# A change to a kernel

A Trainium2 kernel in raw Bass. Each change is traced through the code before it is run; then its result is given, and at the end why.

## The inputs

From the reference program:

~~~python
D_MODEL = 1024
BATCH = 1
SEQ = 512
DEPTH = 2
GRID_W = 64
CTX_LEN = 256
N_EVEN = (DEPTH + 1) // 2
N_ODD = DEPTH // 2
EPS = 1e-6
NA_HEADS = 8
NA_HEAD_DIM = 64
D_A = NA_HEADS * NA_HEAD_DIM
NA_WIN_H_MAX = 8
NA_WIN_W = 16
D_B = 512
CONV_WIDTH = 31
D_IN_AB = 3 * D_A + 2 * D_B
ML_HEADS = 8
ML_QK_DIM = 64
ML_V_DIM = 128
D_CQK = ML_HEADS * ML_QK_DIM
D_CV = ML_HEADS * ML_V_DIM
ML_SHORT_CONV = 5
ML_CHUNK = 128
D_IN_C = 2 * D_CQK + 2 * D_CV + 4 * ML_HEADS
ROPE_BASE = 10000.0
D_FF = ((math.ceil(8 * D_MODEL / 3) + 255) // 256) * 256
kernel_name = 'hybrid_na_conformer_mlstm_dit_block'
_drawn_inputs = setup_inputs
def setup_inputs(seed: int = 0) -> dict:
    key = jax.random.key(seed)
    ks = iter(jax.random.split(key, 40))
    nrm = lambda shape, s: jax.random.normal(next(ks), shape, jnp.float32) * s
    D = D_MODEL
    inp = {}
    inp['x'] = nrm((BATCH, SEQ, D), 1.0)
    inp['c'] = nrm((BATCH, D), 1.0)
    inp['ctx'] = nrm((BATCH, CTX_LEN, D), 1.0)
    inp['c_ctx'] = nrm((D,), 1.0)
    inp['ada_w'] = nrm((DEPTH, D, 6 * D), 0.5 * D ** -0.5)
    inp['ada_b'] = nrm((DEPTH, 6 * D), 0.02)
    inp['norm_mix_g'] = 1.0 + nrm((DEPTH, D), 0.02)
    inp['norm_ffn_g'] = 1.0 + nrm((DEPTH, D), 0.02)
    inp['ffn_w_gate'] = nrm((DEPTH, D, D_FF), D ** -0.5)
    inp['ffn_w_up'] = nrm((DEPTH, D, D_FF), D ** -0.5)
    inp['ffn_w_down'] = nrm((DEPTH, D_FF, D), D_FF ** -0.5)
    inp['ab_w_in'] = nrm((N_EVEN, D, D_IN_AB), D ** -0.5)
    inp['na_q_norm_g'] = 1.0 + nrm((N_EVEN, NA_HEAD_DIM), 0.02)
    inp['na_k_norm_g'] = 1.0 + nrm((N_EVEN, NA_HEAD_DIM), 0.02)
    inp['na_rpb'] = nrm((N_EVEN, NA_HEADS, 2 * NA_WIN_H_MAX - 1, 2 * NA_WIN_W - 1), 0.1)
    inp['conv_w'] = nrm((N_EVEN, CONV_WIDTH, D_B), CONV_WIDTH ** -0.5)
    inp['conv_b'] = nrm((N_EVEN, D_B), 0.02)
    inp['conv_ln_g'] = 1.0 + nrm((N_EVEN, D_B), 0.02)
    inp['conv_ln_b'] = nrm((N_EVEN, D_B), 0.02)
    inp['ab_w_out'] = nrm((N_EVEN, D_A + D_B, D), (D_A + D_B) ** -0.5)
    inp['ml_w_in'] = nrm((N_ODD, D, D_IN_C), D ** -0.5)
    inp['ml_conv_w'] = nrm((N_ODD, ML_SHORT_CONV, 2 * D_CQK), ML_SHORT_CONV ** -0.5)
    inp['ml_conv_b'] = nrm((N_ODD, 2 * D_CQK), 0.02)
    inp['ml_gate_b'] = jnp.concatenate([nrm((N_ODD, 2 * ML_HEADS), 0.1),
                                        3.0 + nrm((N_ODD, 2 * ML_HEADS), 0.5)], axis=-1)
    inp['ml_norm_g'] = 1.0 + nrm((N_ODD, D_CV), 0.02)
    inp['ml_w_out'] = nrm((N_ODD, D_CV, D), D_CV ** -0.5)
    return inp
def setup_inputs(seed=0):
    import zlib
    import numpy as np
    out = dict(_drawn_inputs(seed))
    spreads = {}
    factors = {'norm_mix_g': 8.0,
     'norm_ffn_g': 6.523,
     'na_q_norm_g': 8.0,
     'na_k_norm_g': 8.0,
     'na_rpb': 8.0,
     'conv_b': 8.0,
     'conv_ln_g': 24.254,
     'conv_ln_b': 25.829,
     'ml_conv_b': 64.0,
     'ml_norm_g': 64.0}
    for name, (base, spread) in spreads.items():
        noise = np.random.default_rng([zlib.crc32(name.encode()), seed]).standard_normal(out[name].shape)
        drawn = base * np.exp(spread * noise) if base else spread * noise
        out[name] = __import__('jax').numpy.asarray(drawn.astype(out[name].dtype))
    for name, factor in factors.items():
        out[name] = (out[name] * factor).astype(out[name].dtype)
    return out
~~~

## The kernel

This version passes the check below. Parts that the changes do not touch are left out, as marked.

~~~python
import concourse.bass as bass
from concourse import mybir
from contextlib import ExitStack
import numpy as np
D = 1024
KT = D // 128
LAT, CTX = 512, 256
T = LAT + CTX
F = 2816
FT = F // 128
GD_END = 59
GROUPS = ((0, 8), (8, 8), (16, 6))
GRID = 64
ROWS = LAT // GRID
WIN = 16
TAPS = 31
# ... lines 17 to 19 left out
CH = LAT // 128
NC = T // 128
R_V = 0
R_AB = R_V + 4
# ... lines 24 to 30 left out
SM = {}
# ... lines 32 to 46 left out
KB_OFF = (0, 64, 192, 320, 448)
VSLOT = {1: 0, 2: 1, 3: 2, 5: 3, 6: 4, 0: 5, 4: 6}
VPIECES = ((1, 64, 128), (2, 192, 128), (3, 320, 128), (5, 512, 128), (6, 640, 128), (0, 0, 64), (4, 448, 64))
def key_blocks(t):
    out = [(5, 0, 128), (6, 128, 128)]
    if t < 4:
        n0 = 64 if t == 0 else 128
# ... lines 54 to 75 stand in the diff
    f32, f32r = mybir.dt.float32, mybir.dt.float32r
    ACT, ALU, AX = mybir.ActivationFunctionType, mybir.AluOpType, mybir.AxisListType
    ctx = ExitStack()
    with ctx:
        def sb(name, shape, dt=f32):
            return ctx.enter_context(nc.sbuf_tensor(name, shape, dt))
        def sem(name):
            return ctx.enter_context(nc.semaphore(name))
        X = sb("X", [128, KT, T])
# ... lines 85 to 90 left out
        raw = sb("raw", [128, 2, 1024])
# ... lines 92 to 100 left out
        PS = ctx.enter_context(nc.psum_tensor("PS", [128, 8, 512], f32))
        PSf = PS[:, :, :].rearrange("p b n -> p (b n)")
        G = [PSf[:, 0:1024], PSf[:, 1024:2048]]
        x_spill = nc.dram_tensor("x_spill", (128, KT, LAT), f32, kind="Internal").ap()
        def cn(name):
            return const[:, CN[name][0]:CN[name][1]]
        def sm(name, i, n=1):
            return small[:, SM[name][0] + i:SM[name][0] + i + n]
        ident, flip, ones = cn("ident"), cn("flip"), cn("ones")
        Xf = X[:, :, :].rearrange("p k t -> p (k t)")
        def carve(base, at, *shape):
            n = int(np.prod(shape))
            v = base[:, at:at + n]
            if len(shape) == 2:
                v = v.rearrange("p (a b) -> p a b", a=shape[0])
            if len(shape) == 3:
                v = v.rearrange("p (a b c) -> p a b c", a=shape[0], b=shape[1])
            if len(shape) == 4:
                v = v.rearrange("p (a b c d) -> p a b c d", a=shape[0], b=shape[1], c=shape[2])
            return v, at + n
        ring, at = carve(scr, 0, 2, T)
        ring0 = adaw[:, :, :].rearrange("p a n -> p (a n)")[:, 0:2 * T].rearrange("p (a n) -> p a n", a=2)
        nacc, at = carve(scr, 9216, T)
        nrs, at = carve(scr, at, T)
        assert at <= NSCR
        sg, at = carve(scr, 0, T)
        ftmp, at = carve(scr, at, T)
        adaf, at = carve(scr, 2048, 4, 1024)
        adr_f, at = carve(scr, at, 512)
        adr_0 = scr[:, 8192:9216].rearrange("p (a n) -> p a n", a=2)
        SPAN = LAT + CTX + 30
# ... lines 132 to 152 stand in the diff
        qBs, at = carve(scr, at, 2, T)
        kBs, at = carve(scr, at, 2, T)
        Pb, at = carve(scr, at, 2, 2, 512)
        PTs, at = carve(scr, at, 2, 512)
        atmp, at = carve(scr, at, 16)
        assert at <= NSCR, at
        BX = (0, 448, 960)
        lnt, at = carve(h_early[:, 0], 0, 4, T)
        lnm, at = carve(h_early[:, 0], at, T)
        lno, _ = carve(h_early[:, 1], 0, 2, T)
        hsum, at = carve(Xf, 0, CH, 8, 128)
        kw, at = carve(Xf, at, 2, NC, 128)
        assert at <= KT * T
        vaug, at = carve(scr, 0, 2, NC, 129)
        qpad, at = carve(scr, at, LAT + 4)
        kpad, at = carve(scr, at, LAT + CTX + 8)
        ks, at = carve(scr, at, LAT + 4 + CTX)
        qr, at = carve(scr, at, LAT)
        kr, at = carve(scr, at, LAT)
        mt, at = carve(scr, at, LAT)
        Sst, at = carve(scr, at, 2, 6, 129)
        Eb, at = carve(scr, at, LAT)
        qs, _ = carve(scr, at, LAT)
        Pm, at = carve(scr, at, 2, LAT)
        vt1, _ = carve(scr, at, T)
        qi, at = carve(scr, at, 2, LAT)
        kqm, at = carve(scr, at, LAT)
        ib, at = carve(scr, at, LAT)
        rsel, at = carve(scr, at, LAT)
        nga, at = carve(scr, at, 96)
        assert at <= NSCR, at
        adf = adaw[:, :, :].rearrange("p a n -> p (a n)")
        gall, at = carve(adf, 0, NC, 32)
        lf, at = carve(adf, at, 2, NC, 8)
        bb, at = carve(adf, at, 2, 96)
        ga, at = carve(adf, at, 96)
        gM, at = carve(adf, at, 96)
        gcm, at = carve(adf, at, 2, 48)
        mB, at = carve(adf, at, 96)
        mA, at = carve(adf, at, 96)
        ge, at = carve(adf, at, 3, 96)
        rcol, at = carve(adf, at, 96)
        arow, at = carve(adf, at, 2, 128)
        cmrow, at = carve(adf, at, 2, 128)
        mx48, at = carve(adf, at, 2)
        dM, at = carve(adf, at, 2, 48)
        dcomb, at = carve(adf, at, 2, 6)
        den, at = carve(adf, at, 2, CH)
        ssq, at = carve(adf, at, 2, CH)
        gb, at = carve(adf, at, 32)
        assert at <= 2048, at
        nrow = arow
        eps, qg8 = sb("eps", [128, 1]), sb("qg8", [128, 1])
        wg_raw = Eb[:, 0:256]
        wg_hi, wg_lo = (v[:, 0, 0:256].rearrange("p (k n) -> p k n", k=KT) for v in (c_hi, c_lo))
        s_raw = [sem("raw0_loaded"), sem("raw1_loaded")]
        s_hi, s_lo, s_gemm = sem("w_hi_ready"), sem("w_lo_ready"), sem("product_done")
        s_gf = [sem("psum0_free"), sem("psum1_free")]
# ... lines 211 to 216 left out
        s_sz, s_adr, s_ads = sem("cond_zeroed"), sem("ada_rows_copied"), sem("ada_sums_done")
# ... lines 218 to 221 left out
        s_braw, s_vX, s_v = sem("bias_loaded"), sem("v_transposed"), sem("v_ready")
        s_zero, s_bx, s_pool = sem("zeroed"), sem("bias_masked"), sem("pool_step")
        s_sq, s_ss, s_ln, s_rs = sem("qk_square"), sem("qk_sum"), sem("qk_log"), sem("qk_rstd")
        s_S, s_neg, s_E, s_Pn = sem("scores_ready"), sem("neg_max_ready"), sem("exp_ready"), sem("probs_ready")
# ... lines 226 to 232 stand in the diff
        s_rel = sem('relu_done')
        s_PTa, s_rr = sem("probsT_full_ready"), sem("rsum_inverse")
# ... lines 235 to 252 left out
        def _(sp):
            trig = CN["cos"][0]
            scr_w = scr[:, 0:8192].rearrange("p (a n) -> p a n", a=8)
            sp.dma_start(small[:], A["small"]).then_inc(s_small, 16)
            for i in range(4):
                sp.dma_start(X[:, 2 * i:2 * i + 2], A["xT"][:, 2 * i:2 * i + 2]).then_inc(s_xp[i], 16)
            sp.dma_start(const[:, 0:trig], A["const"][:, 0:trig]).then_inc(s_const, 16)
            for i in range(4):
                if i >= 2:
                    sp.wait_ge(s_adm, 4 * (i - 1))
                for c in range(2):
                    to = 4 * (i % 2) + 2 * c
                    src = A["ada"][8 * c + 2 * i:8 * c + 2 * i + 2].rearrange("a p n -> p a n")
# ... lines 266 to 272 stand in the diff
                sp.dma_start(raw[:, p % 2], A["w"][AB_ROWS[p]]).then_inc(s_raw[p % 2], 16)
            with sp.Fori(10, NR // 2) as i:
                r = sp.snap(2 * i)
                for j in range(2):
                    src = A["w"][bass.ds(sp.snap(r + j), 1)].rearrange("a p n -> p (a n)")
                    sp.wait_ge(s_lo, r + (j - 1))
                    sp.dma_start(raw[:, j], src).then_inc(s_raw[j], 16)
        @block.gpsimd
        def _(pool):
# ... lines 282 to 284 left out
            for c in range(16):
                src = bass.AP(A["rpb"].tensor, 7 * 384 + 7 * 48 + 15 - c, [[384, 8], [-48, 64], [1, 32]])
# ... lines 287 to 289 left out
            def masks(hp):
                if hp:
                    pool.wait_ge(s_mx, 8 * hp)
                for h in range(2):
                    H, b = 2 * hp + h, bx[h]
                    for kind, first, k0, k1, kb0, kn, keep in (
                            (0, 256, 8, 16, 8, 8, "low"), (0, 320, 16, 24, 16, 16, None), (0, 320, 24, 32, 16, 16, "high"),
                            (1, 256, 0, 16, 0, 16, "low"), (1, 384, 16, 32, 16, 16, "high"),
                            (2, 256, 0, 8, 0, 16, "low"), (2, 256, 8, 16, 0, 16, None), (2, 384, 16, 24, 16, 8, "high")):
                        dst = b[:, BX[kind] + first:BX[kind] + first + 8 * kn].rearrange("p (a k) -> p a k", a=8)
                        dst = dst[:, :, k0 - kb0:k1 - kb0]
                        src = braw[:, :, H, k0:k1]
                        if keep is None:
                            i = nc.gpsimd.tensor_copy(dst, src)
                        elif keep == "low":
                            i = nc.gpsimd.affine_select(out=dst, in_=src, compare_op=ALU.is_ge, fill=-BIG, base=8 * k0 + 7,
                                                        pattern=[[0, 8], [8, k1 - k0]], channel_multiplier=-1)
                        else:
# ... lines 308 to 342 stand in the diff
                if n:
                    pool.wait_ge(s_R, n)
                row = nrow[0:48, d, None, :].to_broadcast([48, CH, 128])
                pick = ident[0:48, H:32:8][:, :, None].to_broadcast([48, CH, 128])
                nc.gpsimd.tensor_tensor(rsel[0:48].rearrange("p (c i) -> p c i", c=CH), row, pick, ALU.mult)\
                    .then_inc(s_rs2, 1)
        def split_hi(act, half, j, first=False):
            act.wait_ge(s_raw[j], 16 * half + 16)
            if not first:
                act.wait_ge(s_gemm, 2 * half + (j - 1))
# ... lines 353 to 357 left out
        def product(pe, half, j, m_hi, m_lo, cols, k_tiles=KT, first=False, part=None):
            k0, k1 = part or (0, k_tiles)
# ... lines 360 to 370 left out
            if k1 == k_tiles:
                last.then_inc(s_gemm, 1)
        BOTH = ((0, LAT), (LAT, T))
        ONLY = ((0, LAT),)
# ... lines 375 to 381 stand in the diff
        ADQ = PSf[:, 5 * 512:5 * 512 + 8]
        LAY_COLS = (BOTH, ONLY)
        SH1, SC1, G1, SH2, SC2, G2 = (8 * i for i in range(6))
        NORM_SH = (SH1, SH2, 48 + SH1, 48 + SH2)
# ... lines 386 to 393 left out
        def attn_views(c, U):
            hp, t = U // 6, U % 6
            if t < 4:
                dst = c[:, hp, 0:LAT].rearrange("p (r t c) -> p t c r", r=ROWS, t=4)[:, t]
                return dst, OT[U].rearrange("p (c r) -> p c r", c=16)
            return c[:, hp, LAT + 128 * (t - 4):LAT + 128 * (t - 3)], OT[U]
        def keys(U):
            return 256 + sum(b[2] for b in key_blocks(U % 6)[2:])
# ... lines 402 to 414 stand in the diff
            def ada_load(a):
                if a >= 18:
                    act.wait_ge(s_adm, a - 1)
                act.dma_start(adaw[:, a % 2], A["ada"][a]).then_inc(s_adl[a % 2], 16)
            def norm_square(w, k):
# ... lines 420 to 422 left out
                dst = nacc if k == 0 else norm_ring(w)[:, k % 2]
                nc.scalar.activation(dst[:, 0:cols], X[:, k, 0:cols], ACT.Square).then_inc(s_nsq, 1)
# ... lines 425 to 534 left out
            norm_hi(0, 7)
# ... lines 536 to 566 stand in the diff
                    c0 = (0, 8, 24, 40, 56)[b]
                    nc.scalar.activation(kB[:, KB_OFF[b]:KB_OFF[b] + 8 * n].rearrange("p (a c) -> p a c", a=ROWS),
                                         gr[:, :, c0:c0 + n], ACT.Copy)
# ... lines 570 to 594 stand in the diff
                if U % 6 >= 4 and U >= 2:
                    act.wait_ge(s_Tr, U - 1)
                for h in (1, 0):
                    dst = Pb[:, U % 2, h, 0:nk]
                    src = dst if U % 6 < 4 else PS[:, 4 + h, 0:256]
                    nc.scalar.activation(dst, src, ACT.Exp, bias=tmp(1, U, h), accum_out=tmp(2, U, h)).then_inc(s_E, 1)
            def probs_out(U):
                act.wait_ge(s_Tr, U + 1)
# ... lines 603 to 610 left out
            def attn_hi(U):
                act.wait_ge(s_O, U + 1)
                dst, src = attn_views(c_hi, U)
                nc.scalar.activation(dst, src, ACT.Copy).then_inc(s_ahi, 1)
            def ada_round(r):
                for a in (16 + 2 * r, 17 + 2 * r):
                    ada_load(a)
            def ada_rows_out(r):
                act.wait_ge(s_adm, 16 + 2 * r + 2)
                if r:
# ... lines 621 to 658 stand in the diff
                    probs_out(U)
                if U + 1 < NU:
# ... lines 661 to 696 stand in the diff
                    nc.scalar.activation(lnm, lnm, ACT.Exp, scale=-0.5).then_inc(s_lna, 1)
            nc.scalar.preload_act_table(ACT.Silu)
            for i in range(4):
# ... lines 700 to 702 left out
                nc.scalar.activation(lno[:, i % 2], lnt[:, i], ACT.Silu, scale=sm("ln_g", i), bias=sm("ln_b", i)).then_inc(s_lna, 1)
                act.wait_ge(s_lna, 2 * i + 3)
                nc.scalar.activation(c_hi[:, 4 + i], lno[:, i % 2], ACT.Copy).then_inc(s_lna, 1)
# ... lines 706 to 799 left out
        def _(dve):
# ... lines 801 to 935 left out
                norm_lo(0, 2 * n + 1)
# ... lines 937 to 976 stand in the diff
                V.scalar_tensor_tensor(out=dst, in0=dst, scalar=gn, in1=sq, op0=ALU.mult, op1=ALU.mult).then_inc(s_sc, 1)
            def biased_max(U):
                hp, t, nk = U // 6, U % 6, keys(U)
                dve.wait_ge(s_S, U + 1)
                if t < 4:
                    dve.wait_ge(s_bx, 16 * hp + 16)
                    if U >= 2:
                        dve.wait_ge(s_Tr, U - 1)
                    kind = (0, 1, 1, 2)[t]
                    for h in (1, 0):
                        V.tensor_tensor_reduce(out=Pb[:, U % 2, h, 0:nk], in0=PS[:, 4 + h, 0:nk],
                                               in1=bx[h][:, BX[kind]:BX[kind] + nk], scale=1.0, scalar=-3e38,
                                               op0=ALU.add, op1=ALU.max, accum_out=tmp(0, U, h)).then_inc(s_mx, 1)
                    dve.wait_ge(s_mx, biased_count(U))
                    V.tensor_scalar(tmp(1, U), tmp(0, U), -1.0, None, ALU.mult).then_inc(s_neg, 1)
                else:
# ... lines 993 to 1005 stand in the diff
                hi, _ = attn_views(c_hi, U)
                V.tensor_tensor(dst, src, hi.bitcast(f32), ALU.subtract).then_inc(s_alo, 1)
            def ln_centre(i):
                for y, m in ((convy[i][:, 0:LAT], PSf[:, 0:LAT]), (convy[i][:, 542:798], PSf[:, LAT:T])):
# ... lines 1010 to 1080 stand in the diff
            dve.wait_ge(s_lnd, 16)
# ... lines 1082 to 1167 left out
            def finish(n):
                hp, h, d = n // 4, n % 4 // 2, n % 2
                H = 2 * hp + h
# ... lines 1171 to 1302 left out
        def _(pe):
# ... lines 1304 to 1394 left out
            for n in range(4):
                pe.wait_ge(s_ada0[n], 32)
                if n >= 2:
                    pe.wait_ge(s_adr, n - 1)
# ... lines 1399 to 1404 left out
                pe.wait_ge(s_adr, n + 1)
                ada_sums(adr_0[:, n % 2], ADP[n])
                if n:
# ... lines 1408 to 1419 stand in the diff
                            last = MM(dst[:, a:b], w[:, p % 2, k], m[:, k, a:b],
                                      start=(k == 0 and n == 0), stop=(k == KT - 1 and n == 2))
                if k1 == KT:
                    last.then_inc(s_gemm, 1)
# ... lines 1424 to 1430 stand in the diff
                q, k = qBs[:, hp % 2], kBs[:, hp % 2]
                if t == 0:
                    pe.wait_ge(s_sc, 2 * hp + 2)
                if U:
                    if (U - 1) % 6 < 4:
                        pe.wait_ge(s_mx, biased_count(U - 1))
                    else:
                        pe.wait_ge(s_E, 2 * U)
                heads = (slice(0, 64), slice(64, 128))
                for h, hr in enumerate(heads):
                    last = MM(PS[:, 4 + h, 0:CTX], q[hr, 128 * t:128 * t + 128], k[hr, LAT:T], start=True, stop=True)
                if t < 4:
                    k0, k1 = KB_OFF[t], (KB_OFF + (LAT,))[t + 2]
                    for h, hr in enumerate(heads):
                        last = MM(PS[:, 4 + h, 256:256 + k1 - k0], q[hr, 128 * t:128 * t + 128], k[hr, k0:k1],
                                  start=True, stop=True)
                last.then_inc(s_S, 1)
            def transpose_probs(U):
                for h in (1, 0):
                    if U and h:
                        pe.wait_ge(s_PT, U)
                        pe.wait_ge(s_mod, 3 + min(U, ADA_R + 1))
                    elif U and U <= TAIL:
# ... lines 1454 to 1466 stand in the diff
                        f = 128 * hp + 64 * h
# ... lines 1468 to 1507 stand in the diff
                        for a, b in BOTH:
                            last = MM(PSf[:, a:b], ones, lnt[:, i, a:b], start=(i == 0), stop=(i == 3))
                    last.then_inc(s_lns, 1)
                part = slot_part(2 * U)
                if part:
                    ab_product(*part)
                attend(U)
                if 1 <= U <= ADA_R:
# ... lines 1516 to 1523 stand in the diff
                part = slot_part(2 * U + 1)
                if part:
                    ab_product(*part)
# ... lines 1527 to 1719 left out
    arrays, A = {}, {}
# ... lines 1721 to 1723 left out
        A[name] = nc.dram_tensor(f"in_{name}", a.shape, mybir.dt.from_np(a.dtype), kind="ExternalInput").ap()
# ... lines 1725 to 1729 left out
~~~

## The check

Each version is built for the chip and then run in the instruction-level simulator with its race detector on. The run must end, and the outputs must be finite and agree with the reference within bounds. A version can fail by a data race, a semaphore race, a deadlock, NaN or inf, wrong values, a read of memory that it has not written, or a refusal by the build. The simulator fills memory that was never written with NaN and refuses most reads of bytes that still belong to an earlier tile.

## Change 1, to the kernel above

~~~diff
--- before.py
+++ after.py
@@ -54,22 +54,22 @@
         n1 = 64 if t == 3 else 128
         out += sorted([(t, 256, n0), (t + 1, 256 + n0, n1)], key=lambda b: -b[2])
     return out
-AB_ORDER = tuple((kind, hp) for hp, kinds in ((0, "guqk"), (1, "gu"), (1, "qk"), (2, "gu"), (2, "qk"), (3, "gu"), (3, "qk"))
-                 for kind in kinds)
-AB_ROWS = tuple(range(4)) + tuple(R_AB + 4 * hp + "qkug".index(kind) for kind, hp in AB_ORDER)
+AB = tuple((x[0], int(x[1])) for x in "g0 u0 g1 u1 V0 q0 k0 g2 u2 V1 q1 k1 g3 u3 q2 k2 V2 q3 k3 V3".split())
+AB_P = {x: p for p, x in enumerate(AB)}
+AB_ROWS = tuple(R_V + hp if kind == "V" else R_AB + 4 * hp + "qkug".index(kind) for kind, hp in AB)
 PRE = 10
 NU = 24
-POOL_TAPS = (13, 13, 13, 9)
-DVE_TAPS = tuple(TAPS - n for n in POOL_TAPS)
-DVE_DONE = tuple(sum(DVE_TAPS[:i + 1]) for i in range(4))
-POOL_DONE = tuple(sum(2 * n - 1 for n in POOL_TAPS[:i + 1]) for i in range(4))
 SLOT_K = ((0, 3), (3, 6), (6, 8))
-Q_END = {1: 1, 7: 2, 13: 3}
-G_END = {4: 2, 10: 3}
 ADA_R = 16
 TAIL = 17
 def slot_part(s):
     return (PRE + s // 3, *SLOT_K[s % 3]) if s < 30 else None
+def ended(s):
+    return PRE + s // 3 if 0 <= s < 30 and s % 3 == 2 else None
+def finished(U):
+    return ended(2 * U), ended(2 * U - 1), ended(2 * U - 2), ended(2 * U - 3)
+def kind_of(p):
+    return AB[p] if p is not None else (None, None)
 def biased_count(U):
     return 8 * (U // 6) + 2 * min(U % 6 + 1, 4)
 def program(nc, A, out):
@@ -132,21 +132,20 @@
         glu0, at = carve(Xf, 0, SPAN + 30)
         glu1, at = carve(Xf, at, SPAN + 30)
         braw, at = carve(Xf, at, ROWS, 8, 32)
-        y2, at = carve(Xf, at, SPAN)
-        ptmp, at = carve(Xf, at, SPAN)
+        vT, at = carve(Xf, at, T)
+        adr_m, at = carve(Xf, at, 256)
         sq, at = carve(Xf, at, T)
         assert at <= KT * T
         glus = (glu0, glu1)
         c_up, c_dn = c_early[:, 0, 4 * T:8 * T], c_early[:, 1, 4 * T:8 * T]
         convy012, at = carve(c_dn, 0, 3, SPAN)
-        adr_m, at = carve(c_dn, at, 256)
+        dg, at = carve(c_dn, at, 2, 2, 128)
         assert at <= 4 * T
         bx1, at = carve(c_up, 0, 448 + 512 + 448)
         sgm, at = carve(c_up, at, T)
         convy3, _ = carve(c_up, 4 * T - SPAN, SPAN)
         assert at <= 4 * T - SPAN
         convy = [convy012[:, 0], convy012[:, 1], convy012[:, 2], convy3]
-        vT = convy3[:, 0:T]
         Vt, at = carve(scr, 0, 7, 512)
         bx0, at = carve(scr, at, 448 + 512 + 448)
         bx = (bx0, bx1)
@@ -226,7 +225,7 @@
         s_mx = sem("max_ready")
         s_Tr, s_PT, s_O, s_ahi, s_alo = (sem("probs_transposed"), sem("probsT_ready"), sem("attn_done"),
                                          sem("attn_hi_ready"), sem("attn_lo_ready"))
-        s_conv, s_pc, s_mrg = sem("conv_step"), sem("pool_conv_step"), sem("conv_merged")
+        s_conv = sem("conv_step")
         s_sc, s_sg = sem("qk_scaled"), sem("gate_sigmoid")
         s_lns, s_lnp, s_lna, s_lnd, s_cat = sem("ln_stat_done"), sem("ln_act"), sem("ln_rstd"), sem("ln_step"), sem("cat_ready")
         s_q8, s_eps, s_xpart = sem("gain_scaled"), sem("eps_set"), sem("x_latent_updated")
@@ -266,7 +265,7 @@
                     sp.dma_start(scr_w[:, to:to + 2], src).then_inc(s_ada0[i], 16)
                 if i == 0:
                     for r in range(2):
-                        sp.dma_start(raw[:, r], A["w"][r]).then_inc(s_raw[r], 16)
+                        sp.dma_start(raw[:, r], A["w"][AB_ROWS[r]]).then_inc(s_raw[r], 16)
             sp.dma_start(const[:, trig:NCN], A["const"][:, trig:NCN]).then_inc(s_const, 16)
             for p in range(2, 20):
                 sp.wait_ge(s_lo, p - 1)
@@ -308,35 +307,8 @@
                             i = nc.gpsimd.affine_select(out=dst, in_=src, compare_op=ALU.is_ge, fill=-BIG, base=120 - 8 * k0,
                                                         pattern=[[0, 8], [-8, k1 - k0]], channel_multiplier=1)
                         i.then_inc(s_bx, 1)
-            steps = [0]
-            def pool_conv(i, j0, j1):
-                src = glus[i % 2]
-                for j in range(j0, j1):
-                    tap = DVE_TAPS[i] + j
-                    w = sm("conv_w", TAPS * i + tap)
-                    if j == 0:
-                        pool.wait_ge(s_gf[1], (3, 5, 7, 9)[i])
-                        if i:
-                            pool.wait_ge(s_mrg, i)
-                        nc.gpsimd.tensor_tensor(y2, src[:, tap:tap + SPAN], w.to_broadcast([128, SPAN]), ALU.mult).then_inc(s_pc, 1)
-                        steps[0] += 1
-                        continue
-                    pool.wait_ge(s_pc, steps[0])
-                    nc.gpsimd.tensor_tensor(ptmp, src[:, tap:tap + SPAN], w.to_broadcast([128, SPAN]), ALU.mult).then_inc(s_pc, 1)
-                    pool.wait_ge(s_pc, steps[0] + 1)
-                    nc.gpsimd.tensor_tensor(y2, y2, ptmp, ALU.add).then_inc(s_pc, 1)
-                    steps[0] += 2
-            masks(0)
-            pool_conv(0, 0, POOL_TAPS[0])
-            pool_conv(1, 0, 6)
-            masks(1)
-            pool_conv(1, 6, POOL_TAPS[1])
-            pool_conv(2, 0, 4)
-            masks(2)
-            pool_conv(2, 4, POOL_TAPS[2])
-            pool_conv(3, 0, 4)
-            masks(3)
-            pool_conv(3, 4, POOL_TAPS[3])
+            for hp in range(4):
+                masks(hp)
             pool.wait_ge(s_g2, GD_END)
             for n in range(16):
                 H, d = n // 2, n % 2
@@ -375,7 +347,14 @@
         SSA = PSf[:, 2048:2048 + T]
         SSB = PSf[:, 3072:3072 + T]
         SSR = PSf[:, 1024:1024 + T]
-        AB_DST = {0: PSf[:, 0:T], 1: SSR, 2: SSB, 3: PSf[:, 0:T], 4: SSR, 5: SSB, 6: PSf[:, 0:T], 7: SSR, 8: SSB, 9: PSf[:, 0:T]}
+        def ab_dst(p):
+            return (PSf[:, 0:T], SSR, SSB)[p % 3] if p < PRE else PSf[:, 0:T]
+        def evicted(engine, p):
+            engine.wait_ge(s_gf[p % 2], p // 2 + 1)
+        def evicting(engine, p):
+            engine.wait_ge(s_gemm, p + 1)
+            if p >= 2:
+                engine.wait_ge(s_gf[p % 2], p // 2)
         OT = [PS[:, 6 if U < TAIL or U == NU - 1 else 2 + U % 2, 0:128] for U in range(NU)]
         ADP = [PSf[:, (4 + n % 2) * 512 + 8 * n:(4 + n % 2) * 512 + 8 * n + 8] for n in range(4)]
         ADM = PS[:, 7, 0:4]
@@ -402,13 +381,13 @@
         def tmp(n, U, h=None):
             at = 4 * n + 2 * (U % 2)
             return atmp[:, at:at + 2] if h is None else atmp[:, at + h:at + h + 1]
+        def v_base(i):
+            return 2048 if i == 0 else 1024
         def transpose_v(pe, i):
-            if i:
-                pe.wait_ge(s_v, 2 * i)
-            pe.wait_ge(s_gf[i % 2], i // 2 + 1)
+            evicted(pe, AB_P["V", i])
             for b, c, size in VPIECES:
-                s = VSLOT[b]
-                last = nc.tensor.transpose(PSf[0:size, 2048 + 128 * s:2176 + 128 * s], vT[:, c:c + size], ident)
+                at = v_base(i) + 128 * VSLOT[b]
+                last = nc.tensor.transpose(PSf[0:size, at:at + 128], vT[:, c:c + size], ident)
             last.then_inc(s_vX, 1)
         @block.scalar
         def _(act):
@@ -536,31 +515,30 @@
             def split_next(p):
                 split_hi(act, p // 2, p % 2)
             def v_out(i):
-                act.wait_ge(s_gemm, i + 1)
+                p = AB_P["V", i]
+                evicting(act, p)
                 if i:
                     act.wait_ge(s_vX, i)
-                g = AB_DST[i]
+                g = ab_dst(p)
                 gr = g[:, 0:LAT].rearrange("p (a c) -> p a c", a=ROWS)
                 nc.scalar.activation(vT[:, 0:64].rearrange("p (a c) -> p a c", a=8), gr[:, :, 0:8], ACT.Copy)
                 for b in range(3):
                     nc.scalar.activation(vT[:, 64 + 128 * b:192 + 128 * b].rearrange("p (a c) -> p a c", a=8),
                                          gr[:, :, 8 + 16 * b:24 + 16 * b], ACT.Copy)
                 nc.scalar.activation(vT[:, 448:512].rearrange("p (a c) -> p a c", a=8), gr[:, :, 56:64], ACT.Copy)
-                nc.scalar.activation(vT[:, LAT:T], g[:, LAT:T], ACT.Copy).then_inc(s_gf[i % 2], 1)
+                nc.scalar.activation(vT[:, LAT:T], g[:, LAT:T], ACT.Copy).then_inc(s_gf[p % 2], 1)
             def q_out(p, hp):
-                g, qB = AB_DST[p if p < PRE else 0], qBs[:, hp % 2]
-                act.wait_ge(s_gemm, p + 1)
-                act.wait_ge(s_gf[p % 2], p // 2)
+                g, qB = ab_dst(p), qBs[:, hp % 2]
+                evicting(act, p)
                 if hp >= 2:
                     act.wait_ge(s_S, 6 * hp - 6)
                 nc.scalar.activation(qB[:, 0:LAT].rearrange("p (c a) -> p a c", a=ROWS),
                                      g[:, 0:LAT].rearrange("p (a c) -> p a c", a=ROWS), ACT.Copy)
                 nc.scalar.activation(qB[:, LAT:T], g[:, LAT:T], ACT.Copy).then_inc(s_gf[p % 2], 1)
             def k_out(p, hp):
-                g, kB = AB_DST[p if p < PRE else 0], kBs[:, hp % 2]
+                g, kB = ab_dst(p), kBs[:, hp % 2]
                 gr = g[:, 0:LAT].rearrange("p (a c) -> p a c", a=ROWS)
-                act.wait_ge(s_gemm, p + 1)
-                act.wait_ge(s_gf[p % 2], p // 2)
+                evicting(act, p)
                 if hp >= 2:
                     act.wait_ge(s_S, 6 * hp - 6)
                 for b, n in enumerate((8, 16, 16, 16, 8)):
@@ -570,25 +548,34 @@
                 nc.scalar.activation(kB[:, LAT:T], g[:, LAT:T], ACT.Copy).then_inc(s_gf[p % 2], 1)
             def qk_square(p, m):
                 src = (qBs, kBs)[m % 2][:, m // 2 % 2]
-                act.wait_ge(s_gf[p % 2], p // 2 + 1)
+                evicted(act, p)
                 if m:
                     act.wait_ge(s_sc, m)
                 nc.scalar.activation(sq, src, ACT.Square).then_inc(s_sq, 1)
             def qk_rstd(m):
                 act.wait_ge(s_ss, m + 1)
-                nc.scalar.activation(sq, SSA if m == 0 else SSR, ACT.Ln, scale=1.0 / 64, bias=eps[:]).then_inc(s_ln, 1)
+                nc.scalar.activation(sq, SSA if m < 2 else SSR, ACT.Ln, scale=1.0 / 64, bias=eps[:]).then_inc(s_ln, 1)
                 act.wait_ge(s_ln, m + 1)
                 nc.scalar.activation(sq, sq, ACT.Exp, scale=-0.5).then_inc(s_rs, 1)
             def g_out(p, hp):
-                act.wait_ge(s_gemm, p + 1)
-                act.wait_ge(s_gf[p % 2], p // 2)
+                evicting(act, p)
                 if hp:
-                    act.wait_ge(s_gf[1], 2 * hp + 1)
-                nc.scalar.activation(sgm, AB_DST[p if p < PRE else 0], ACT.Copy).then_inc(s_gf[p % 2], 1)
+                    evicted(act, AB_P["u", hp - 1])
+                nc.scalar.activation(sgm, ab_dst(p), ACT.Copy).then_inc(s_gf[p % 2], 1)
             def g_sigmoid(p):
-                act.wait_ge(s_gf[p % 2], p // 2 + 1)
+                evicted(act, p)
                 nc.scalar.activation(sgm, sgm, ACT.Sigmoid).then_inc(s_sg, 1)
                 nc.scalar.preload_act_table_set(LOG_EXP)
+            def ab_out(p):
+                kind, hp = kind_of(p)
+                if kind in ("q", "k", "g"):
+                    {"q": q_out, "k": k_out, "g": g_out}[kind](p, hp)
+                if kind == "V":
+                    v_out(hp)
+            def ab_square(p):
+                kind, hp = kind_of(p)
+                if kind in ("q", "k"):
+                    qk_square(p, 2 * hp + (kind == "k"))
             def exponentials(U):
                 act.wait_ge(s_neg, U + 1)
                 nk = keys(U)
@@ -621,38 +608,34 @@
                     act.wait_ge(s_ads, 4 + r)
                 nc.scalar.activation(adr_m, PS[:, 3, 256:512], ACT.Copy).then_inc(s_adr, 1)
             split_next(2)
+            ab_out(0)
+            g_sigmoid(0)
             split_next(3)
-            v_out(0)
             split_next(4)
-            v_out(1)
+            ab_out(2)
+            g_sigmoid(2)
             split_next(5)
-            v_out(2)
             split_next(6)
-            g_out(4, 0)
-            g_sigmoid(4)
-            v_out(3)
+            ab_out(4)
+            ada_round(0)
             split_next(7)
-            ada_round(0)
+            ab_out(5)
+            qk_square(5, 0)
+            qk_rstd(0)
             split_next(8)
-            q_out(6, 0)
-            qk_square(6, 0)
-            qk_rstd(0)
+            ab_out(6)
+            qk_square(6, 1)
             split_next(9)
-            k_out(7, 0)
-            qk_square(7, 1)
+            ab_out(7)
+            qk_rstd(1)
+            g_sigmoid(7)
             split_next(10)
-            g_out(8, 1)
-            g_sigmoid(8)
-            qk_rstd(1)
-            split_next(11)
             exponentials(0)
             for U in range(NU):
-                w_b = (2 * U - 1) // 3 if U and (2 * U - 1) % 3 == 2 and U <= 15 else None
-                w_a = 2 * U // 3 if 2 * U % 3 == 2 and U <= 14 else None
-                q1 = Q_END.get(U - 1)
-                k1, k2 = Q_END.get(U - 2), Q_END.get(U - 3)
-                if k1:
-                    k_out(PRE + w_b, k1)
+                a, b, a1, b2 = finished(U)
+                if U == 0:
+                    v_out(1)
+                ab_out(b)
                 if 1 <= U <= ADA_R:
                     ada_rows_out(U - 1)
                 if U <= 15:
@@ -661,36 +644,37 @@
                     exponentials(U + 1)
                 if U > 15:
                     probs_out(U)
-                if k1:
-                    qk_square(PRE + w_b, 2 * k1 + 1)
-                if q1:
-                    qk_rstd(2 * q1)
-                if k2:
-                    qk_rstd(2 * k2 + 1)
-                if w_b is not None:
-                    split_next(PRE + 2 + w_b)
-                if U - 1 in G_END:
-                    g_sigmoid(PRE + 2 * (U - 1) // 3)
-                if U in Q_END:
-                    q_out(PRE + w_a, Q_END[U])
-                    qk_square(PRE + w_a, 2 * Q_END[U])
-                if U in G_END:
-                    g_out(PRE + w_a, G_END[U])
-                if U in (18, 19):
-                    for i in range(2 * U - 36, 2 * U - 34):
+                ab_square(b)
+                for p in (a1, b2):
+                    kind, hp = kind_of(p)
+                    if kind in ("q", "k"):
+                        qk_rstd(2 * hp + (kind == "k"))
+                if U == 0:
+                    split_next(11)
+                if b is not None:
+                    split_next(b + 2)
+                if kind_of(a1)[0] == "g":
+                    g_sigmoid(a1)
+                ab_out(a)
+                ab_square(a)
+                if U in (16, 17):
+                    for i in range(2 * U - 32, 2 * U - 30):
                         act.wait_ge(s_lnd, 2 * i + 2)
                         nc.scalar.activation(lnt[:, i, 0:LAT], convy[i][:, 0:LAT], ACT.Square).then_inc(s_lnp, 1)
                         nc.scalar.activation(lnt[:, i, LAT:T], convy[i][:, 542:798], ACT.Square).then_inc(s_lnp, 1)
                 attn_hi(U)
-                if w_a is not None:
-                    split_next(PRE + 2 + w_a)
+                if a is not None:
+                    split_next(a + 2)
                 if U + 1 < ADA_R:
                     ada_round(U + 1)
                 if U == 19:
-                    act.wait_ge(s_mrg, 4)
+                    act.wait_ge(s_conv, 4 * TAPS)
                     act.wait_ge(s_sc, 8)
+                    act.wait_ge(s_vX, 4)
+                    act.wait_ge(s_bx, 64)
+                    act.wait_ge(s_ads, 4 + ADA_R)
                     act.dma_start(X[:], A["xT"]).then_inc(s_x, 16)
-                if U == 20:
+                if U == 18:
                     act.wait_ge(s_lns, 2)
                     nc.scalar.activation(lnm, PSf[:, 0:T], ACT.Ln, scale=1.0 / 512, bias=eps[:]).then_inc(s_lna, 1)
                     act.wait_ge(s_lna, 1)
@@ -937,40 +921,34 @@
             def split_rest(p):
                 split_lo(dve, p // 2, p % 2)
             def v_in(i):
+                at = v_base(i)
                 dve.wait_ge(s_vX, i + 1)
                 V.tensor_copy(Vt[:, 0:5, 128 * i:128 * i + 128],
-                              PSf[:, 2048:2048 + 640].rearrange("p (b f) -> p b f", b=5)).then_inc(s_v, 1)
+                              PSf[:, at:at + 640].rearrange("p (b f) -> p b f", b=5)).then_inc(s_v, 1)
                 V.tensor_copy(Vt[0:64, 5:7, 128 * i:128 * i + 128],
-                              PSf[0:64, 2048 + 640:2048 + 896].rearrange("p (b f) -> p b f", b=2)).then_inc(s_v, 1)
+                              PSf[0:64, at + 640:at + 896].rearrange("p (b f) -> p b f", b=2)).then_inc(s_v, 1)
             cs = [0]
             def conv_steps(n):
                 for _ in range(n):
-                    i = next(i for i in range(4) if cs[0] < DVE_DONE[i])
-                    j = cs[0] - (DVE_DONE[i] - DVE_TAPS[i])
+                    i, j = cs[0] // TAPS, cs[0] % TAPS
                     y, src, w = convy[i], glus[i % 2][:, j:j + SPAN], sm("conv_w", TAPS * i + j)
                     if j:
                         dve.wait_ge(s_conv, cs[0])
                         V.scalar_tensor_tensor(out=y, in0=src, scalar=w, in1=y, op0=ALU.mult, op1=ALU.add)\
                             .then_inc(s_conv, 1)
                     else:
-                        dve.wait_ge(s_gf[1], (3, 5, 7, 9)[i])
+                        evicted(dve, AB_P["u", i])
                         V.tensor_scalar(y, src, w, sm("conv_b", i), ALU.mult, ALU.add).then_inc(s_conv, 1)
                     cs[0] += 1
-            def merge(i):
-                assert cs[0] >= DVE_DONE[i]
-                dve.wait_ge(s_conv, DVE_DONE[i])
-                dve.wait_ge(s_pc, POOL_DONE[i])
-                V.tensor_tensor(convy[i], convy[i], y2, ALU.add).then_inc(s_mrg, 1)
             def glu_out(p, i):
-                g, dst = AB_DST[p if p < PRE else 0], glus[i % 2]
-                dve.wait_ge(s_gemm, p + 1)
-                dve.wait_ge(s_gf[1], p // 2)
+                g, dst = ab_dst(p), glus[i % 2]
+                evicting(dve, p)
                 dve.wait_ge(s_sg, i + 1)
                 if i >= 2:
-                    dve.wait_ge(s_conv, DVE_DONE[i - 2])
-                    dve.wait_ge(s_pc, POOL_DONE[i - 2])
+                    assert cs[0] >= TAPS * (i - 1)
+                    dve.wait_ge(s_conv, TAPS * (i - 1))
                 V.tensor_tensor(dst[:, 15:15 + LAT], g[:, 0:LAT], sgm[:, 0:LAT], ALU.mult)
-                V.tensor_tensor(dst[:, 557:557 + CTX], g[:, LAT:T], sgm[:, LAT:T], ALU.mult).then_inc(s_gf[1], 1)
+                V.tensor_tensor(dst[:, 557:557 + CTX], g[:, LAT:T], sgm[:, LAT:T], ALU.mult).then_inc(s_gf[p % 2], 1)
             def qk_scale(m):
                 dst, gn = (qBs, kBs)[m % 2][:, m // 2 % 2], (qg8[:], sm("k_g", 0))[m % 2]
                 dve.wait_ge(s_rs, m + 1)
@@ -993,13 +971,13 @@
                     V.tensor_reduce(out=tmp(1, U), in_=PS[:, 4:6, 0:nk], axis=AX.X, op=ALU.max, negate=True)\
                         .then_inc(s_neg, 1)
             def normalise(U):
-                nk = keys(U)
                 dve.wait_ge(s_E, 2 * U + 2)
                 V.reciprocal(tmp(3, U), tmp(2, U)).then_inc(s_rr, 1)
                 dve.wait_ge(s_rr, U + 1)
+                if U >= 2:
+                    dve.wait_ge(s_Tr, U - 1)
                 for h in (1, 0):
-                    V.tensor_scalar(Pb[:, U % 2, h, 0:nk], Pb[:, U % 2, h, 0:nk], tmp(3, U, h), None, ALU.mult)\
-                        .then_inc(s_Pn, 1)
+                    V.tensor_scalar(dg[:, U % 2, h], ident, tmp(3, U, h), None, ALU.mult).then_inc(s_Pn, 1)
             def attn_lo(U):
                 dve.wait_ge(s_ahi, U + 1)
                 dst, src = attn_views(c_lo, U)
@@ -1010,71 +988,75 @@
                     V.scalar_tensor_tensor(out=y, in0=m, scalar=-1.0 / 512, in1=y, op0=ALU.mult, op1=ALU.add)\
                         .then_inc(s_lnd, 1)
             split_rest(2)
-            split_rest(3)
-            split_rest(4)
-            v_in(0)
-            split_rest(5)
-            v_in(1)
-            split_rest(6)
-            v_in(2)
-            split_rest(7)
             dve.wait_ge(s_q8, 1)
             dve.wait_ge(s_zero, 4)
-            glu_out(5, 0)
-            v_in(3)
+            glu_out(1, 0)
+            split_rest(3)
             conv_steps(4)
+            split_rest(4)
+            conv_steps(5)
+            glu_out(3, 1)
+            split_rest(5)
+            conv_steps(6)
+            split_rest(6)
+            conv_steps(5)
+            split_rest(7)
+            v_in(0)
+            conv_steps(5)
+            qk_scale(0)
+            conv_steps(2)
             split_rest(8)
-            conv_steps(3)
-            qk_scale(0)
+            conv_steps(6)
             split_rest(9)
-            conv_steps(6)
+            qk_scale(1)
+            conv_steps(5)
+            glu_out(8, 2)
             split_rest(10)
-            qk_scale(1)
-            conv_steps(3)
-            glu_out(9, 1)
-            split_rest(11)
             biased_max(0)
+            conv_steps(2)
             normalise(0)
-            TAPS_AT = (4, 4) + 10 * (3,) + (5, 5, 4, 4, 4)
+            conv_steps(4)
+            TAPS_AT = 6 * (5,) + 5 * (6,) + 4 * (5,)
             for U in range(NU):
-                w_b = (2 * U - 1) // 3 if U and (2 * U - 1) % 3 == 2 and U <= 15 else None
-                w_a = (2 * U - 2) // 3 if U and (2 * U - 2) % 3 == 2 and U <= 15 else None
-                if U - 2 in G_END:
-                    glu_out(PRE + w_b, G_END[U - 2])
+                a, b, a1, b2 = finished(U)
+                if kind_of(b)[0] == "u":
+                    glu_out(b, kind_of(b)[1])
                 if U + 1 < NU:
                     biased_max(U + 1)
                 taps = TAPS_AT[U] if U < len(TAPS_AT) else 0
-                if w_a is not None:
-                    split_rest(PRE + 2 + w_a)
-                    conv_steps(min(1, taps))
-                else:
-                    conv_steps(min(2, taps))
+                early = min(taps, 2)
+                for p in (a1, b2, AB_P["V", 1] if U == 1 else None):
+                    if kind_of(p)[0] == "V":
+                        v_in(kind_of(p)[1])
+                        early = 0
+                if a1 is not None or U == 0:
+                    split_rest(a1 + 2 if U else 11)
+                    early = min(taps, 1)
+                conv_steps(early)
                 if U + 1 < NU:
                     normalise(U + 1)
-                if w_b is not None:
-                    split_rest(PRE + 2 + w_b)
-                if Q_END.get(U - 1):
-                    qk_scale(2 * Q_END[U - 1])
-                if Q_END.get(U - 3):
-                    qk_scale(2 * Q_END[U - 3] + 1)
-                conv_steps(taps - min(1 if w_a is not None else 2, taps))
-                if U in (2, 7, 12, 16):
-                    merge((2, 7, 12, 16).index(U))
-                if U in (17, 18):
+                if b is not None:
+                    split_rest(b + 2)
+                for p in (a1, b2):
+                    kind, hp = kind_of(p)
+                    if kind in ("q", "k"):
+                        qk_scale(2 * hp + (kind == "k"))
+                conv_steps(taps - early)
+                if U in (15, 16):
                     dve.wait_ge(s_lns, 1)
-                    ln_centre(2 * U - 34)
-                    ln_centre(2 * U - 33)
+                    ln_centre(2 * U - 30)
+                    ln_centre(2 * U - 29)
                 if 1 <= U <= ADA_R:
                     dve.wait_ge(s_ads, 4 + U)
                     mod_add(14 + 2 * U, 2, ADM.rearrange("p (a s) -> p a s", s=2))
-                if U in (21, 22):
+                if U in (19, 20):
                     dve.wait_ge(s_lna, 2)
                     dve.wait_ge(s_lnp, 8)
-                    for i in range(2 * U - 42, 2 * U - 40):
+                    for i in range(2 * U - 38, 2 * U - 36):
                         for (a, b), y in (((0, LAT), convy[i][:, 0:LAT]), ((LAT, T), convy[i][:, 542:798])):
                             V.tensor_tensor(lnt[:, i, a:b], y, lnm[:, a:b], ALU.mult).then_inc(s_lnd, 1)
                 attn_lo(U)
-            assert cs[0] == DVE_DONE[3]
+            assert cs[0] == 4 * TAPS, cs[0]
             dve.wait_ge(s_mod, 20)
             gain(1, sm("ffn_g", 0, 8))
             dve.wait_ge(s_amod, 5)
@@ -1408,12 +1390,11 @@
                     first_pair(0, 0, (BOTH, BOTH), 2 * n - 2, 2 * n)
             first_pair(0, 0, (BOTH, BOTH), 6, 8)
             def ab_product(p, k0=0, k1=KT):
-                dst = AB_DST[p] if p < PRE else AB_DST[0]
+                dst = ab_dst(p)
                 if k0 == 0:
                     pe.wait_ge(s_lo, p + 1)
-                    before = {2: None, 3: 0, 4: 1, 5: 2, 6: 3, 7: 4, 8: 5, 9: 6}.get(p, p - 1)
-                    if before is not None:
-                        pe.wait_ge(s_gf[before % 2], before // 2 + 1)
+                    if p >= 3:
+                        evicted(pe, p - 3 if p < PRE else p - 1)
                 for k in range(k0, k1):
                     for n, (w, m) in enumerate(((w_hi, h_hi), (w_hi, h_lo), (w_lo, h_hi))):
                         for a, b in BOTH:
@@ -1424,7 +1405,7 @@
             def qk_sum(m):
                 pe.wait_ge(s_sq, m + 1)
                 for a, b in BOTH:
-                    last = MM((SSA if m == 0 else SSR)[:, a:b], cn("pair"), sq[:, a:b], start=True, stop=True)
+                    last = MM((SSA if m < 2 else SSR)[:, a:b], cn("pair"), sq[:, a:b], start=True, stop=True)
                 last.then_inc(s_ss, 1)
             def scores(U):
                 hp, t = U // 6, U % 6
@@ -1454,13 +1435,16 @@
                         pe.wait_ge(s_alo, U)
                     pe.wait_ge(s_Pn, 2 * U + 2 - h)
                     for n, (b, c, size) in enumerate(key_blocks(U % 6)):
-                        last = nc.tensor.transpose(PS[0:size, 6 + h, 128 * n:128 * n + 128], Pb[:, U % 2, h, c:c + size], ident)
+                        last = MM(PS[0:size, 6 + h, 128 * n:128 * n + 128], Pb[:, U % 2, h, c:c + size], dg[:, U % 2, h],
+                                  start=True, stop=True)
                 last.then_inc(s_Tr, 1)
             def attend(U):
                 hp = U // 6
                 pe.wait_ge(s_PT, U + 1)
                 if U > TAIL:
                     pe.wait_ge(s_alo, U - 1)
+                if U == TAIL:
+                    pe.wait_ge(s_v, 8)
                 blocks = key_blocks(U % 6)
                 for n, (b, _, size) in enumerate(blocks):
                     for h in range(2):
@@ -1468,40 +1452,43 @@
                         last = MM(OT[U][64 * h:64 * h + 64], Vt[0:size, VSLOT[b], f:f + 64],
                                   PTs[0:size, h, 128 * n:128 * n + 128], start=(n == 0), stop=(n == len(blocks) - 1))
                 last.then_inc(s_O, 1)
-            ab_product(2)
+            for p in range(2, 6):
+                ab_product(p)
             transpose_v(pe, 0)
-            ab_product(3)
-            transpose_v(pe, 1)
-            ab_product(4)
-            transpose_v(pe, 2)
-            ab_product(5)
-            transpose_v(pe, 3)
-            ab_product(6)
-            ab_product(7, 0, 4)
-            pe.wait_ge(s_v, 8)
+            ab_product(6, 0, 4)
+            pe.wait_ge(s_v, 2)
             qk_sum(0)
-            ab_product(7, 4, 8)
+            ab_product(6, 4, 8)
+            ab_product(7)
+            qk_sum(1)
             ab_product(8)
-            qk_sum(1)
+            scores(0)
             ab_product(9)
-            pe.wait_ge(s_gf[0], 5)
-            scores(0)
+            evicted(pe, 8)
             for U in range(NU):
                 if U + 1 < NU:
                     scores(U + 1)
                 transpose_probs(U)
-                m = 2 * Q_END[U - 1] if U - 1 in Q_END else 2 * Q_END[U - 3] + 1 if U - 3 in Q_END else None
-                if m:
-                    pe.wait_ge(s_adr, 4 + min(U, ADA_R))
-                    qk_sum(m)
-                if U == 17:
-                    pe.wait_ge(s_mrg, 4)
-                    pe.wait_ge(s_gf[1], 10)
+                a, b, a1, b2 = finished(U)
+                m = vi = None
+                for p in (a1, b2, AB_P["V", 1] if U == 1 else None):
+                    kind, hp = kind_of(p)
+                    if kind in ("q", "k"):
+                        m = 2 * hp + (kind == "k")
+                        pe.wait_ge(s_adr, 4 + min(U, ADA_R))
+                        qk_sum(m)
+                    if kind == "V":
+                        vi = hp
+                        pe.wait_ge(s_adr, 4 + min(U, ADA_R))
+                        transpose_v(pe, vi)
+                if U == 15:
+                    pe.wait_ge(s_conv, 4 * TAPS)
+                    evicted(pe, 19)
                     for i in range(4):
                         MM(PSf[:, 0:LAT], ones, convy[i][:, 0:LAT], start=(i == 0), stop=(i == 3))
                         last = MM(PSf[:, LAT:T], ones, convy[i][:, 542:798], start=(i == 0), stop=(i == 3))
                     last.then_inc(s_lns, 1)
-                if U == 20:
+                if U == 18:
                     pe.wait_ge(s_lnd, 8)
                     for i in range(4):
                         pe.wait_ge(s_lnp, 2 * i + 2)
@@ -1516,8 +1503,10 @@
                     pe.wait_ge(s_adr, 4 + U)
                     ada_sums(adr_m, ADM, 2)
                 if U < ADA_R:
-                    if m:
+                    if m is not None:
                         pe.wait_ge(s_ln, m + 1)
+                    if vi is not None:
+                        pe.wait_ge(s_v, 2 * vi + 2)
                     for a in (16 + 2 * U, 17 + 2 * U):
                         pe.wait_ge(s_adl[a % 2], 16 * ((a - 16) // 2) + 16)
                         ada_row(adaw[:, a % 2], 3, 2 + a % 2)
~~~

### Trace

**Step 1. Hunks in order.**
- Tables: AB is 20 products, V included; POOL/DVE tap split and Q_END/G_END go; `ended`, `finished`, `kind_of` are added.
- Carves: vT, adr_m move into Xf; y2/ptmp go; dg goes into c_dn.
- Semaphores s_pc, s_mrg go. SP loads `AB_ROWS[r]`.
- Pool: the conv taps go, the masks remain.
- `ab_dst`, `evicted`, `evicting`: banks 0-1, 2-3, 6-7; s_gf, s_gemm.
- `transpose_v`: base 2048 for V0, otherwise 1024.
- ACT: v_out, q/k/g_out, prologue, loop, LN two units earlier, more waits before the X reload.
- DVE: v_in, all 31 taps, glu_out, dg instead of scaling Pb, loop.
- PE: ab_product, qk_sum, probability transpose as a matmul with dg, V transposes in the loop, LN at 15 and 18.

**Step 2. Order and space.** Indices: g0 0, u0 1, g1 2, u1 3, V0 4, q0 5, k0 6, g2 7, u2 8, V1 9, q1 10, k1 11, g3 12, u3 13, q2 14, k2 15, V2 16, q3 17, k3 18, V3 19. Xf: 828+828+2048+768+256+768 = 5496 of 6144 words. c_dn: 2394+512 = 2906 of 3072. c_up: 1408+768 = 2176 of 2274. All fit.

**Step 3. Is X still being read when vT, adr_m and glu land in it?** The earliest write is `glu_out(1, 0)`, behind `s_gemm` 2, the end of the first pair, which consumed every k-tile of h. V0's write sits behind `s_gemm` 5. The pool zeroing before `s_zero` 4 is in left-out lines.

**Step 4. Can s_gf counts be met by the wrong engine?** Odd products increment s_gf[1] as u0, u1 (DVE), q0, g2, V1, k1 (ACT), u3 (DVE), k2, q3, V3 (ACT). Before each, `engine.wait_ge(s_gf[p % 2], p // 2)` demands all earlier increments: p=13 waits 6, p=15 waits 7. Even ones likewise, with u2 (p=8) on DVE waiting 4. Each level has one possible meeting.

**Step 5. Product banks.** p=3 reuses banks 0-1 after `evicted(pe, 0)`, p=4 banks 2-3 after 1, p=5 banks 6-7 after 2, on to p=9 after 6. p=10 on stays in 0-1 after p-1. Bank 3 is next written by ada_row at U=0, after g2 (p=7): slot 0 runs first and waits evicted 9, s_gf[1] ≥ 5, which includes p=7. Bank 6/7 at transpose_probs(0) is covered by `evicted(pe, 8)`.

**Step 6. Prologue deadlock?** ACT: split 2, g0, sigmoid, split 3 (gemm 2), split 4 (gemm 3 = product 2), g1 (evicted u0), split 5 (gemm 4). DVE: split 2, glu0 (s_sg 1), split 3, split 4, glu1 (gemm 4, s_sg 2), split 5. PE product 3 needs s_lo 4 and product 4 s_lo 5, both before glu1. V0: ACT copies after split 6, PE transposes after product 5, and DVE reaches v_in(0) after split 7, whose gemm 6 is product 5. PE waits s_v 2, then s_sq 1, which ACT gives after split 7. split 8 needs gemm 7, after qk_sum(0). qk_sum(1) needs s_sq 2; ACT's square waits s_sc 1, given by DVE. scores(0) needs s_sc 2; qk_scale(1) follows split 9, whose gemm 8 is product 7. No cycle.

**Step 7. SSA shared by V0, both sums and scores.** V0 uses 2048-2943 (banks 4-5); qk_sum(0) follows s_v 2. qk_sum(1) follows s_sq 2, which ACT issues after s_sc 1, hence after the m=0 Ln finished. scores(0) waits `s_sc` 2, after the second Ln. Ordered.

**Step 8. V1 to V3 in banks 2-3.** The span 1024-1919 overlaps the ada row at bank 3, 256:512. U=1: `pe.wait_ge(s_adr, 5)` puts ACT's row copy first; `s_v` 4 precedes the next ada_row. V2: product 16 ends at s=20, a at U=10, a1 at U=11; s_v 6 is waited there, before attend(12). V3: ends s=29, b at U=15, b2 at U=16; no s_v wait follows there since U=ADA_R, but no ada_row runs either. attend(16) uses bank 6, and attend(17), into bank 3, carries `pe.wait_ge(s_v, 8)`. qk_sum's SSR is released by `s_ln` before ada_row; the last is m=7 at U=14. a1 needs U≡2 and b2 U≡1 mod 3, so they never coincide.

**Step 9. Diagonal matmul.** `MM(PS[0:size, 6+h, ...], Pb[..c:c+size], dg[...])` gives Pbᵀ·diag(1/sum), the normalised transpose. Both operands are fp32 SBUF and output is one bank. The exponentials are at most 1, so no inf meets a zero. PE reads Pb behind s_Pn, which follows DVE's `s_E` 2U+2. Rewriting dg[U%2] waits `s_Tr` U-1, the transpose of U-2. Rewriting Pb has the same wait in biased_max, or on ACT for t ≥ 4. Several start=True blocks in a bank clear bits and not data, as the Trainium skill's PSUM page says, and none accumulates.

**Step 10. Taps.** Prologue 4+5+6+5+5+2+6+5+2+4 = 44; loop 30+30+20 = 80; total 124 = 4·31. glu2 needs 31, having 38. glu3 (p=13, s=11, b at U=6) needs 62, having 44+30 = 74; channel 3 begins at tap 93, later. All taps finish at U=14, and PE's `s_conv` 124 comes at U=15.

**Step 11. Does the loop close at U=1, 6 and 13?** U=1: slot 3 (p=11) needs q1 evicted; ACT reaches it after exponentials(2), which depends on scores(2), already issued. DVE's v_in(1) comes after biased_max(2) and needs only ACT's row copy and PE. U=6: slot 12 waits u3; DVE's glu_out is first in that iteration and gemm 14 was reached at U=5. U=13: ACT's square of k3 waits s_sc 7; DVE scales m=6 in the same iteration after normalise(14), whose exponentials ACT issued earlier. scores(6), (12), (18) run at U=5, 11, 17; their scales end at U=4, 10, 14.

**Step 12. Layer norm moves.** lnt overlays h_early; ACT's U=16 write follows gemm 20 through V3's v_out. s_lnd is 4 after U=15 and 8 after U=16; ACT asks 2, 4, then 6, 8. PE at U=18 waits s_lnd 8, so banks 0-1 are no longer read. DVE's overwrite of lnt at U=19 waits s_lna 2, behind s_lns 2.

**Step 13. X reload at U=19.** Readers: glus (`s_conv` 124), sq (`s_sc` 8), vT (`s_vX` 4), braw (`s_bx` 64 = 4·16), adr_m (`s_ads` 20). Every tenant of Xf has a wait. dg's bytes are overwritten only by the later c_lo rows, whose stores come after DVE's attn_lo(23), behind s_O 24.

**Step 14. Weighing.** No fault was followed to an end. The riskiest new access is V3's transpose in banks 2-3 against OT[17], closed by `pe.wait_ge(s_v, 8)`. What remains is the unprinted pool zeroing wait, which DVE now meets earlier, and left-out uses of removed names. The forecast is a pass.

Verdict before the run: it passes the check (chance of passing: 83 in 100).

### Result

The version passed the check. It also gave the right result on a Trainium2 chip.

## Why change 1 passed

A near version deadlocked:

~~~text
DeadlockException: Deadlock detected!
simulate(): machine quiescent with 21 timeline(s) still parked — deadlock:
  core 0 I-10316: parked on SemWait { wait: SyncWait { sync_type: semaphore, id: 103, ant_name: Some("w_lo_ready"), wait_mode: sem_ge_reg, wait_value: None, wait_reg: Some("SP_tmp_114") }, receive_overhead_ns: 0 }
  core 0 I-2870: parked on SemWait { wait: SyncWait { sync_type: semaphore, id: 151, ant_name: Some("scores_ready"), wait_mode: sem_ge_imm, wait_value: Some(18), wait_reg: None }, receive_overhead_ns: 7 }
[cut]
~~~

From that version to this one:

~~~diff
--- before.py
+++ after.py
@@ -1471,5 +1471,5 @@
                 transpose_probs(U)
                 a, b, a1, b2 = finished(U)
-                m = i = None
+                m = vi = None
                 for p in (a1, b2, AB_P["V", 1] if U == 1 else None):
                     kind, hp = kind_of(p)
@@ -1479,7 +1479,7 @@
                         qk_sum(m)
                     if kind == "V":
-                        i = hp
+                        vi = hp
                         pe.wait_ge(s_adr, 4 + min(U, ADA_R))
-                        transpose_v(pe, i)
+                        transpose_v(pe, vi)
                 if U == 15:
                     pe.wait_ge(s_conv, 4 * TAPS)
@@ -1506,6 +1506,6 @@
                     if m is not None:
                         pe.wait_ge(s_ln, m + 1)
-                    if i is not None:
-                        pe.wait_ge(s_v, 2 * i + 2)
+                    if vi is not None:
+                        pe.wait_ge(s_v, 2 * vi + 2)
                     for a in (16 + 2 * U, 17 + 2 * U):
                         pe.wait_ge(s_adl[a % 2], 16 * ((a - 16) // 2) + 16)
~~~

The fragile place is PE's release of banks 2-3 after a V transpose, because the variable that carries the V index must survive two loops before it is tested. In iteration `U == 15`, `finished(15)` gives b = product 19, while `a1` and `b2` are None, so no V is transposed and `vi` stays None. The layer-norm loop `for i in range(4)` then runs. Because the flag is `vi`, that loop leaves it alone, `if vi is not None` is false, and PE goes on.

In the near version the flag was `i`, so the loop left it at 3. With `U < ADA_R` (15 < 16) PE then waited for `s_v` to reach 2·3+2 = 8. Counts 7 and 8 come from `v_in(3)`, which waits for `transpose_v(pe, 3)`, issued by the same PE queue at U=16. PE waited on its own later instruction.

The message fits. PE had issued scores(16), so `scores_ready` stood at 17; the wait for 18 is likely `biased_max(17)` on DVE. The SP wait on `w_lo_ready` is likely downstream. The other loop, at `U == 18`, is harmless since 18 ≥ 16. The rule is Python's: a `for` target rebinds a name in the same scope. It comes from the code.

The trace in hindsight. The forecast was right. Step 8 came closest: it placed V3's transpose at U=16 and saw that "no s_v wait follows there since U=ADA_R", both true on recount. It took the `s_v` wait to fire only after a V transpose and never asked what the two `for i in range(4)` loops rebind, the point that the near version's run turned on. Recounted and correct: 5496 and 2906 words, 44 + 80 = 124 taps, product slots, s_lnd 4 and 8. Steps 3, 6, 12 and 13 lean on left-out lines (pool zeroing, `split_lo`, h_early, c_lo). The result settles the doubt over the zeroing wait and the removed names for this program.

To carry over. When unrolled Python code carries an optional index from one block to a later conditional wait, check that no loop between them rebinds the name, and that whatever the increment of any wait so produced needs from that queue is issued before the wait.
